# A change to a kernel

A Trainium2 kernel in Tile for eight cores. Each change is traced through the code before it is run; then its result is given, and at the end why.

## The inputs

From the reference program:

~~~python
D_MODEL = 1024
BATCH = 1
SEQ = 512
DEPTH = 1
CHUNK = 64
QUERY_BLOCK = 128
HEAD_DIM = 64
SB_HEADS = 8
RW_HEADS = 8
BRANCH_WIDTH = 512
N_BRANCHES = 2
DECAY_LORA = 64
ICLR_LORA = 64
GATE_LORA = 160
D_FF = 2816
CONV_WIDTH = 3
NORM_EPS = 1e-6
GN_EPS = 64e-5
SB_COLS = 3 * BRANCH_WIDTH
RW_COLS = 3 * BRANCH_WIDTH + DECAY_LORA + ICLR_LORA + GATE_LORA
GATE_COLS = N_BRANCHES * D_MODEL
IN_COLS = SB_COLS + RW_COLS + GATE_COLS
kernel_name = "stickbreak_rwkv7_gated_hybrid"
_drawn_inputs = setup_float32
def setup_float32(seed: int = 0) -> dict:
    key = jax.random.key(0)
    ks = jax.random.split(key, 26)
    L = DEPTH
    def nrm(k, shape, scale):
        return scale * jax.random.normal(k, shape, jnp.float32)
    def gain(k, shape):
        return 1.0 + 0.02 * jax.random.normal(k, shape, jnp.float32)
    return {
        "x": jax.random.normal(ks[0], (BATCH, SEQ, D_MODEL), jnp.float32),
        "attn_norm_g": gain(ks[1], (L, D_MODEL)),
        "w_in": nrm(ks[2], (L, D_MODEL, IN_COLS), D_MODEL ** -0.5),
        "q_norm_g": gain(ks[3], (L, HEAD_DIM)),
        "k_norm_g": gain(ks[4], (L, HEAD_DIM)),
        "rwkv_shift_mu": jax.random.uniform(ks[5], (L, RW_COLS), jnp.float32),
        "decay_base": jax.random.uniform(ks[6], (L, BRANCH_WIDTH), jnp.float32, minval=-6.0, maxval=1.0),
        "decay_up": nrm(ks[7], (L, DECAY_LORA, BRANCH_WIDTH), 0.5 * DECAY_LORA ** -0.5),
        "iclr_base": jax.random.uniform(ks[8], (L, BRANCH_WIDTH), jnp.float32, minval=-1.0, maxval=1.0),
        "iclr_up": nrm(ks[9], (L, ICLR_LORA, BRANCH_WIDTH), 0.5 * ICLR_LORA ** -0.5),
        "out_gate_up": nrm(ks[10], (L, GATE_LORA, BRANCH_WIDTH), GATE_LORA ** -0.5),
        "key_k": 0.85 + 0.02 * jax.random.normal(ks[11], (L, BRANCH_WIDTH), jnp.float32),
        "key_a": gain(ks[12], (L, BRANCH_WIDTH)),
        "bonus_rk": nrm(ks[13], (L, RW_HEADS, HEAD_DIM), 0.1),
        "group_norm_w": gain(ks[14], (L, BRANCH_WIDTH)),
        "group_norm_b": nrm(ks[15], (L, BRANCH_WIDTH), 0.02),
        "branch_gate_b": nrm(ks[16], (L, N_BRANCHES, D_MODEL), 0.02),
        "w_branch": nrm(ks[17], (L, N_BRANCHES, BRANCH_WIDTH, D_MODEL), BRANCH_WIDTH ** -0.5),
        "w_out": nrm(ks[18], (L, D_MODEL, D_MODEL), D_MODEL ** -0.5),
        "ffn_norm_g": gain(ks[19], (L, D_MODEL)),
        "w_ffn_up": nrm(ks[20], (L, D_MODEL, 2 * D_FF), D_MODEL ** -0.5),
        "ffn_conv_w": nrm(ks[21], (L, CONV_WIDTH, 2 * D_FF), CONV_WIDTH ** -0.5),
        "ffn_conv_b": nrm(ks[22], (L, 2 * D_FF), 0.02),
        "w_ffn_down": nrm(ks[23], (L, D_FF, D_MODEL), D_FF ** -0.5),
    }
def setup_float32(seed=0):
    import zlib
    import numpy as np
    out = dict(_drawn_inputs(seed))
    spreads = {}
    factors = {'attn_norm_g': 3.549,
     'q_norm_g': 200.0,
     'k_norm_g': 200.0,
     'decay_up': 7.688,
     'key_k': 200.0,
     'key_a': 8.0,
     'group_norm_w': 185.15,
     'group_norm_b': 191.933,
     'branch_gate_b': 8.0,
     'ffn_norm_g': 21.847,
     'ffn_conv_b': 22.493}
    for name, (base, spread) in spreads.items():
        noise = np.random.default_rng([zlib.crc32(name.encode()), seed]).standard_normal(out[name].shape)
        drawn = base * np.exp(spread * noise) if base else spread * noise
        out[name] = __import__('jax').numpy.asarray(drawn.astype(out[name].dtype))
    for name, factor in factors.items():
        out[name] = (out[name] * factor).astype(out[name].dtype)
    return out
def setup_inputs():
    return {k: jnp.asarray(v).astype(jnp.bfloat16) for k, v in setup_float32(0).items()}
~~~

## The kernel

This version passes the check below. Parts that the changes do not touch are left out, as marked.

~~~python
from contextlib import ExitStack
import numpy as np
import ml_dtypes
import concourse.bass as bass
import concourse.tile as tile
from concourse import mybir
GROUPS = [list(range(8))]
AF = mybir.ActivationFunctionType
ALU = mybir.AluOpType
BF = mybir.dt.bfloat16
F32 = mybir.dt.float32
NORM_EPS = 1e-6
GN_EPS = 64e-5
DECAY_SCALE = float(np.exp(-0.5))
NEG = -1.0e30
WARM0 = 7
WARM0B = 9
WARM1 = 4
WARM2 = 2
WARM3 = 1
ORDER = """
r_wa r_k r_ksh r_u r_r r_n r_v s_qkP r_E s_qkA r_A1 s_pg0:0
# ... lines 23 to 76 left out
def kernel(tc, ins, outs):
    nc = tc.nc
    V, A, G, T = nc.vector, nc.scalar, nc.gpsimd, nc.tensor
    mm = T.matmul
# ... lines 81 to 83 left out
    NCT = ctab.shape[1]
    NC1 = coff["EARLY"]
    with ExitStack() as es:
        P = es.enter_context(tc.sbuf_pool(name="sb", bufs=1))
        WK = es.enter_context(tc.sbuf_pool(name="wk", bufs=2))
        es2 = ExitStack()
        PR = es2.enter_context(tc.psum_pool(name="pr", bufs=4))
        PB = es2.enter_context(tc.psum_pool(name="pb", bufs=3))
        es.enter_context(tc.manual_schedule(engines={mybir.EngineType.Activation, mybir.EngineType.SP, mybir.EngineType.PE, mybir.EngineType.DVE, mybir.EngineType.Pool}))
        def ps(name):
            return PR.tile([128, 512], F32, name=name, tag="bank")
        def pl(name):
            return PR.tile([128, 512], F32, name=name, tag="long", bufs=1)
        def pb(name):
            return PB.tile([128, 512], F32, name=name, tag="bank")
        def copy2(i, out, in_):
            if i == 0:
                V.tensor_copy(out=out, in_=in_)
            else:
                A.copy(out, in_)
        xs = P.tile([64, 1024], BF, name="xs")
        nc.sync.dma_start(out=xs[:], in_=ins["x"][0])
        rg8 = P.tile([8, 128], BF, name="rg8")
        nc.sync.dma_start(out=rg8[:], in_=ins["attn_norm_g"][0].rearrange("(k p) -> k p", p=128))
        ct = P.tile([128, NC1], BF, name="ct")
        nc.sync.dma_start(out=ct[:], in_=cdram[:, 0:NC1])
        ct2 = P.tile([128, NCT - NC1], BF, name="ct2")
        def C(n):
            o, w = coff[n]
            return ct[:, o:o + w] if o < NC1 else ct2[:, o - NC1:o - NC1 + w]
        ident = C("ident")
        wi = ins["w_in"][0].rearrange("(k p) c -> p k c", p=128)
        mu = ins["rwkv_shift_mu"]
        w_wa = P.tile([128, 8, 128], BF, name="w_wa")
        nc.sync.dma_start(out=w_wa[:], in_=wi[:, :, 3072:3200])
        rb = P.tile([4, 128], BF, name="rb")
        ra = P.tile([10, 64], BF, name="ra")
        w_rw = P.tile([128, 3, 8, 64], BF, name="w_rw")
        dup_w = P.tile([128, 64], BF, name="dup_w")
        nc.sync.dma_start(out=ra[0:3, :], in_=mu[0, 0:1536].rearrange("(i c) -> i c", i=3)[:, bass.ds(pid * 64, 64)])
        rows = ("decay_base", "iclr_base", "key_k", "key_a", "bonus_rk", "group_norm_w", "group_norm_b")
        one = P.tile([128, 512], BF, name="one")
        G.memset(one[:], 1.0)
        G.memset(rb[:], 0.0)
        epsn = P.tile([128, 1], F32, name="epsn")
        G.memset(epsn[:], NORM_EPS)
        H = P.tile([128, 8, 8, 64], BF, name="H", tag="H")
# ... lines 131 to 136 left out
        epsg = P.tile([128, 1], F32, name="epsg")
        G.memset(epsg[:], GN_EPS)
        rst = P.tile([128, 256], F32, name="rst")
        G.memset(rst[:], 1.0)
        G.memset(rst[:].rearrange("p (c t) -> p c t", t=64)[:, :, 0:1], 0.0)
        zero = P.tile([128, 128], BF, name="zero")
        G.memset(zero[:], 0.0)
        zero128 = zero[:]
        for i in range(7):
            G.dma_start(out=ra[3 + i:4 + i, :], in_=ins[rows[i]][0, 0:1, :] if i == 4 else ins[rows[i]][0:1, :])
        pwm = pl("pwm")
        for i in range(WARM0):
# ... lines 149 to 151 left out
        junk = P.tile([64, 1024], BF, name="junk", tag="nla")
        ss = P.tile([64, 1], F32, name="ss")
        ss2 = P.tile([64, 2], F32, name="ss2")
# ... lines 155 to 157 left out
        rs1 = P.tile([64, 1], F32, name="rs1")
# ... lines 159 to 161 left out
        hn = P.tile([64, 1024], BF, name="hn", tag="nlb")
# ... lines 163 to 165 left out
        cG = P.tile([128, 8], F32, name="cG")
        V.tensor_copy(out=cG[:], in_=pg8[:].bitcast(BF)[:, 0:8])
        hl = P.tile([128, 8, 64], BF, name="hl")
# ... lines 169 to 172 left out
        def gather(cc, dst, src, make):
            for i in range(2):
                ks = slice(4 * i, 4 * i + 4)
                make(ks)
                inc = cc.remote_dma_broadcast_einops(dst[:, :, ks, :].rearrange("p r k t -> p r (k t)"), src[:, ks, :].rearrange("p k t -> p (k t)"), remote_sem=cc.sems[i], repeat="R p f -> S p R f")
                cc.wait_inc(cc.sems[i], inc, acquire=[dst[:, :, ks, :]])
        gather(cc1, H, hl, lambda ks: V.tensor_tensor(hl[:, ks], ptb[:, ks], cG[:, ks].unsqueeze(2).to_broadcast([128, 4, 64]), ALU.mult))
        es1.close()
        def hold(tile_ap, src_ap):
            G.tensor_copy(out=tile_ap, in_=src_ap)
# ... lines 183 to 188 left out
        OB = P.tile([128, 8, 64], BF, name="OB")
# ... lines 190 to 193 left out
        xT = P.tile([128, 8, 64], BF, name="xT")
# ... lines 195 to 199 left out
        cB = P.tile([128, 4], F32, name="cB")
        V.tensor_copy(out=cB[:], in_=pc[:].bitcast(BF)[:, 0:4])
        omB = P.tile([128, 3], F32, name="omB")
        V.tensor_scalar(omB[:], cB[:, 0:3], -1.0, 1.0, ALU.mult, ALU.add)
        qkg = P.tile([128, 1], F32, name="qkg")
        V.tensor_copy(out=qkg[:], in_=cB[:, 3:4])
        V.tensor_scalar(qkg[0:64, :], cB[0:64, 3:4], 0.125, None, ALU.mult)
        w_sb = P.tile([128, 8, 128], BF, name="w_sb")
# ... lines 208 to 210 left out
        w_g = P.tile([128, 8, 128], BF, name="w_g")
        nc.sync.dma_start(out=w_g[:], in_=wi[:, :, 3200:3328])
        w_vg = P.tile([128, 8, 96], BF, name="w_vg")
        nc.sync.dma_start(out=w_vg[:, :, 0:64], in_=wi[:, :, bass.ds(pid * 64 + 1024, 64)])
        nc.sync.dma_start(out=w_vg[:, :, 64:96], in_=wi[:, :, 3328:3360])
        w_pg = P.tile([128, 2, 8, 128], BF, name="w_pg")
        for i in range(2):
            nc.sync.dma_start(out=w_pg[:, i], in_=wi[:, :, bass.ds(pid * 128 + (3360 + 1024 * i), 128)])
        ogu = P.tile([128, 2, 64], BF, name="ogu")
        nc.sync.dma_start(out=ogu[:, 0, :], in_=ins["out_gate_up"][0, 0:128, :])
        nc.sync.dma_start(out=ogu[64:96, 1, :], in_=ins["out_gate_up"][0, 128:160, :])
        rc = P.tile([34, 128], BF, name="rc")
# ... lines 223 to 227 left out
        for i in range(3):
            n = 128 if i < 2 else 96
            for t in range(3):
                nc.sync.dma_start(out=rc[10 + i * 6 + 2 * t:12 + i * 6 + 2 * t, 0:n], in_=cw[t, :, bass.ds(pid * 352 + 128 * i, n)])
            nc.sync.dma_start(out=rc[28 + 2 * i:30 + 2 * i, 0:n], in_=cbb[0, :, bass.ds(pid * 352 + 128 * i, n)])
        w_br = P.tile([128, 8, 1024], BF, name="w_br", tag="w_br")
        for n in range(2):
            nc.sync.dma_start(out=w_br[64 * n:64 * n + 64], in_=ins["w_branch"][0, n].rearrange("(h c) d -> c h d", c=64))
        w_o = P.tile([128, 8, 1024], BF, name="w_o", tag="w_o")
        nc.sync.dma_start(out=w_o[:], in_=ins["w_out"][0].rearrange("(k p) d -> p k d", p=128))
        w_up = P.tile([128, 2, 8, 352], BF, name="w_up")
# ... lines 239 to 241 left out
        w_dn = P.tile([128, 3, 1024], BF, name="w_dn")
        nc.sync.dma_start(out=w_dn[:, 0:2, :], in_=ins["w_ffn_down"][0, 0:256, :].rearrange("(k p) d -> p k d", p=128))
        nc.sync.dma_start(out=w_dn[0:96, 2, :], in_=ins["w_ffn_down"][0, 256:352, :])
        def proj_full(dst, w):
            for k in range(8):
                mm(dst, w[:, k, :], H[:, :, k, :], start=k == 0, stop=k == 7)
        def proj_packed(dst, w):
            for k in range(8):
                for h in range(2):
                    mm(dst[64 * h:64 * h + 64, 0:256], w[:, k, :], H[:, 4 * h:4 * h + 4, k, :], start=k == 0, stop=k == 7)
        j2 = lambda t: t[:].rearrange("p (j t) -> p j t", j=2)
        c4 = lambda t: t[:].rearrange("p j (c t) -> p (j c) t", t=64)
        def two(ap, n):
            return ap.unsqueeze(1).to_broadcast([128, 2, n])
        def v256(p):
            return p[:].rearrange("p (j c) -> p j c", j=2)
        def v128(p, o=0):
            return p[:, o:o + 256].rearrange("p (j c) -> p j c", j=2)
        cA = P.tile([128, 10], F32, name="cA")
        MU_R, MU_K, MU_V, DB, IB, KK, KA, BRK, GW, GB = [cA[:, i:i + 1] for i in range(10)]
        omA = P.tile([128, 3], F32, name="omA")
        omKA = P.tile([128, 1], F32, name="omKA")
# ... lines 264 to 273 left out
        def r_wa():
            pwa = [ps("pwa0"), ps("pwa1")]
            a = WK.tile([128, 513], F32, name="shf", tag="shf")
            G.memset(a[:, 0:1], 0.0)
            r.xwa = P.tile([128, 512], BF, name="xwa")
# ... lines 279 to 282 left out
            for h in range(2):
                c = slice(256 * h, 256 * h + 256)
                A.activation(a[:, 256 * h + 1:256 * h + 257], pwa[h][:, 0:256], AF.Copy, scale=cB[:, 0:1])
                V.scalar_tensor_tensor(r.xwa[:, c], pwa[h][:, 0:256], omB[:, 0:1], a[:, c], ALU.mult, ALU.add)
            for h in range(2):
                c = slice(256 * h, 256 * h + 256)
                A.activation(r.xwa[0:64, c], r.xwa[0:64, c], AF.Tanh)
        def r_k():
            r.pk = ps("prk")
            proj_packed(r.pk, w_rw[:, 1])
        def shift_a(pp, i):
            a = WK.tile([128, 257], F32, name="shp", tag="shp")
            G.memset(a[0:64, 0:1], 0.0)
            A.activation(a[:, 1:257], pp[:, 0:256], AF.Copy, scale=cA[:, i:i + 1])
            A.activation(a[64:128, 0:1], pp[0:64, 255:256], AF.Copy, scale=cA[0:64, i:i + 1])
            return a
        def shift_v(pp, i, a, out):
            V.scalar_tensor_tensor(out, pp[:, 0:256], omA[:, i:i + 1], a[:, 0:256], ALU.mult, ALU.add)
        def r_ksh():
            a = WK.tile([128, 257], F32, name="shp", tag="shp")
            G.memset(a[0:64, 0:1], 0.0)
            V.tensor_scalar(a[:, 1:257], r.pk[:, 0:256], MU_K, None, ALU.mult)
            V.tensor_scalar(a[64:128, 0:1], r.pk[0:64, 255:256], cA[0:64, 1:2], None, ALU.mult)
            r.xk = P.tile([128, 256], F32, name="xk", tag="xk")
            shift_v(r.pk, 1, a, r.xk[:])
        def r_u():
# ... lines 309 to 314 left out
            r.sg = P.tile([128, 256], F32, name="sg", tag="sg")
            A.activation(r.sg[:], pu[:, 0:256], AF.Sigmoid, bias=DB)
            r.ic = P.tile([128, 256], F32, name="ic")
            A.activation(r.ic[:], pic[:, 0:256], AF.Sigmoid, bias=IB)
            r.ls = P.tile([128, 256], F32, name="ls", tag="ls")
            V.tensor_tensor_scan(r.ls[:], rst[:], r.sg[:], 0.0, ALU.mult, ALU.add)
            r.lm = P.tile([128, 256], F32, name="lm", tag="lm")
            V.tensor_tensor(r.lm[:], r.ls[:], r.sg[:], ALU.subtract)
            r.ksq = P.tile([128, 256], BF, name="ksq")
            A.activation(r.ksq[:], r.xk[:], AF.Square, scale=KK)
            A.preload_act_table_set(SET6)
        def r_r():
            r.pr = ps("prr")
            proj_packed(r.pr, w_rw[:, 0])
        def r_n():
            pn = ps("pn")
            mm(pn[:, 0:256], C("bd"), r.ksq[:], start=True, stop=True)
            r.rn = P.tile([128, 256], F32, name="rn", tag="rn")
            V.tensor_scalar(r.rn[:], pn[:, 0:256], 1e-24, None, ALU.max)
        def r_v():
            r.pv = pb("prv")
            proj_packed(r.pv, w_rw[:, 2])
        def r_E():
            A.activation(r.rn[:], r.rn[:], AF.Ln)
            A.activation(r.rn[:], r.rn[:], AF.Exp, scale=-0.5)
            E1 = P.tile([128, 256], F32, name="E1")
            E2 = P.tile([128, 256], F32, name="E2")
            E3 = P.tile([128, 256], F32, name="E3", tag="E3")
# ... lines 343 to 346 left out
            r.xr = P.tile([128, 256], F32, name="xr")
            kk = P.tile([128, 256], F32, name="kk", tag="kk")
            V.scalar_tensor_tensor(kk[:], r.xk[:], KK, r.rn[:], ALU.mult, ALU.mult)
            r.AR = P.tile([128, 2, 256], BF, name="AR")
            r.Bt = P.tile([128, 2, 128], BF, name="Bt")
            r.Kt = P.tile([128, 2, 128], BF, name="Kt")
            r.Bh = P.tile([128, 2, 128], BF, name="Bh")
            r.Kh = P.tile([128, 2, 128], BF, name="Kh")
            bb = P.tile([128, 256], F32, name="bb", tag="bb")
# ... lines 356 to 358 left out
            fk = P.tile([128, 256], F32, name="fk", tag="fk")
            G.tensor_scalar(fk[:], r.ic[:], KA, omKA[:], ALU.mult, ALU.add)
            r.k2 = P.tile([128, 256], F32, name="k2")
# ... lines 362 to 364 left out
        def r_E2():
            V.tensor_tensor(r.AR[:, :, 128:256], j2(r.xr), j2(r.E2), ALU.mult)
            V.tensor_tensor(r.Kt[:], j2(r.k2), j2(r.E1), ALU.mult)
        def r_X():
            a = shift_a(r.pv, 2)
            r.xv = P.tile([128, 256], BF, name="xv")
            shift_v(r.pv, 2, a, r.xv[:])
        def r_G():
            E4 = r.E2[:].rearrange("p (c t) -> p c t", t=64)[:, :, 63:64]
            e4b = E4.to_broadcast([128, 4, 64])
            G.tensor_tensor(c4(r.Bh), c4(r.Bt), e4b, ALU.mult)
            G.tensor_tensor(c4(r.Kh), c4(r.Kt), e4b, ALU.mult)
            e4s = P.tile([64, 8], F32, name="e4s")
            for h in range(2):
                G.tensor_copy(out=e4s[:, 4 * h:4 * h + 4], in_=E4[64 * h:64 * h + 64, :, 0])
            r.Dg = P.tile([64, 8, 64], BF, name="Dg")
            G.tensor_tensor(r.Dg[:], ident[0:64, 0:64].unsqueeze(1).to_broadcast([64, 8, 64]), e4s[:].unsqueeze(2).to_broadcast([64, 8, 64]), ALU.mult)
            r.rk = P.tile([128, 256], BF, name="rk")
            G.tensor_tensor(r.rk[:], r.xr[:], r.k2[:], ALU.mult)
# ... lines 384 to 386 left out
        def r_A1():
            pa = [pl("pa0"), ps("pa1")]
            for j in range(2):
                for h in range(2):
                    hs = slice(64 * h, 64 * h + 64)
                    mm(pa[h][:, 128 * j:128 * j + 128], r.AR[hs, j, 0:128], r.Bt[hs, j, :], start=True, stop=True)
            for j in range(2):
                for h in range(2):
                    hs = slice(64 * h, 64 * h + 64)
                    mm(pa[h][:, 256 + 128 * j:384 + 128 * j], r.Bt[hs, j, :], r.AR[hs, j, 0:128], start=True, stop=True)
            msk = C("sl8su8").rearrange("p (u c) -> p u c", u=2).unsqueeze(2).to_broadcast([128, 2, 2, 128])
            for h in range(2):
                n8 = P.tile([128, 2, 2, 128], BF, name="n8%d" % h, tag="n8%d" % h)
                V.tensor_tensor(n8[:], pa[h][:].rearrange("p (u j c) -> p u j c", u=2, j=2), msk, ALU.mult)
                it = P.tile([128, 2, 128], BF, name="it%d" % h)
# ... lines 402 to 404 left out
        def r_nb():
            for h in (1, 0):
                nt = P.tile([128, 2, 128], BF, name="nt%d" % h)
                V.tensor_tensor(nt[:], v128(r.pb[h], 256), two(C("su64iu64")[:, 0:128], 128), ALU.mult)
                gt = P.tile([128, 2, 128], BF, name="gt%d" % h)
                G.tensor_tensor(gt[:], nt[:], two(ident, 128), ALU.subtract)
                r.GT[h] = gt
        def r_A2():
            p = [ps("pb%d" % h) for h in range(2)]
            for j in range(2):
                for h in range(2):
                    hs = slice(64 * h, 64 * h + 64)
                    mm(p[h][:, 128 * j:128 * j + 128], r.Bt[hs, j, :], r.AR[hs, j, 128:256], start=True, stop=True)
            for h in range(2):
                nb = P.tile([128, 2, 128], BF, name="nb%d" % h)
                V.tensor_tensor(nb[:], v128(p[h]), two(C("su64iu64")[:, 128:256], 128), ALU.mult)
                r.NB[h] = nb
        def r_nk():
            p = [ps("pkm%d" % h) for h in range(2)]
            for j in range(2):
                for h in range(2):
                    hs = slice(64 * h, 64 * h + 64)
                    mm(p[h][:, 256 * j:256 * j + 256], r.Kt[hs, j, :], r.AR[hs, j, :], start=True, stop=True)
            for h in range(2):
                nk = P.tile([128, 2, 256], BF, name="nk%d" % h)
                V.tensor_tensor(nk[:], B2(p[h][:]), two(C("su64iu64"), 256), ALU.mult)
                r.NK[h] = nk
        r.IS, r.X4T, r.IQ, r.X, r.Z = [[None] * 2 for _ in range(5)]
        def r_s(h):
            p = ps("s%d" % h)
            v = v256(p)
            n8 = r.N8[h]
            for j in range(2):
                mm(v[:, j, 0:128], n8[:, 1, j, :], n8[:, 0, j, :], start=True, stop=True)
                mm(v[:, j, 128:256], n8[:, 0, j, :], n8[:, 1, j, :], start=True, stop=True)
            t = P.tile([128, 2, 256], BF, name="is%d" % h, tag="is%d" % h)
            V.tensor_tensor(t[:].rearrange("p j (u c) -> p (j u) c", u=2), p[:].rearrange("p (a c) -> p a c", c=128), ident.unsqueeze(1).to_broadcast([128, 4, 128]), ALU.add)
            r.IS[h] = t
        def r_q(h):
# ... lines 444 to 450 left out
            iq = P.tile([128, 2, 128], BF, name="iq%d" % h)
            V.tensor_tensor(iq[:], v[:, :, 128:256], two(C("ident2"), 128), ALU.add)
            x4 = P.tile([128, 2, 128], BF, name="x4%d" % h)
            A.copy(x4[:], v[:, :, 0:128])
            r.X4T[h], r.IQ[h] = x4, iq
        def r_x8(h):
            p = ps("x8%d" % h)
            v = v256(p)
            for j in range(2):
                mm(v[:, j, 0:128], r.X4T[h][:, j, :], r.IQ[h][:, j, :], start=True, stop=True)
                mm(v[:, j, 128:256], r.IQ[h][:, j, :], r.X4T[h][:, j, :], start=True, stop=True)
            x = P.tile([128, 2, 256], BF, name="x8%d" % h, tag="x8%d" % h)
            V.tensor_copy(out=x[:, :, 0:128], in_=v[:, :, 0:128])
            A.copy(x[:, :, 128:256], v[:, :, 128:256])
            r.X[h] = x
        def r_tok():
# ... lines 467 to 474 left out
            r.Vt = P.tile([128, 2, 128], BF, name="Vt")
            A.copy(r.Vt[:], v)
            r.Rt = [P.tile([128, 2, 128], BF, name="Rt%d" % h) for h in range(2)]
            for h in range(2):
                A.copy(r.Rt[h][:, :, 0:64], patb[:, :, 64 * h:64 * h + 64])
        def r_z(m, h):
            p = ps("z%d" % h)
            v = v128(p)
            for j in range(2):
                mm(v[:, j, :], r.GT[h][:, j, :], r.X[h][:, j, 0:128], start=True, stop=True)
            z = P.tile([128, 2, 128], BF, name="z%d_%d" % (m, h))
            V.tensor_copy(out=z[:], in_=v)
            r.Z[h] = z
        def r_x(m, h):
# ... lines 489 to 492 left out
            for j in range(2):
                if not last:
                    mm(v[:, j, 0:128], C("ident2"), x[:, j, 0:128], start=True, stop=False)
                    mm(v[:, j, 0:128], x[:, j, 128:256], r.Z[h][:, j, :], start=False, stop=True)
                mm(v[:, j, 128:256], C("ident2"), x[:, j, 128:256], start=True, stop=False)
                mm(v[:, j, 128:256], r.Z[h][:, j, :], x[:, j, 128:256], start=False, stop=True)
            y = P.tile([128, 2, 256], BF, name="x%d_%d" % (m, h))
            if last:
                V.tensor_tensor(y[:, :, 128:256], v[:, :, 128:256], two(C("m%d" % m)[:, 128:256], 128), ALU.mult)
            else:
                for u in (slice(0, 128), slice(128, 256)):
                    V.tensor_tensor(y[:, :, u], v[:, :, u], two(C("m%d" % m)[:, u], 128), ALU.mult)
            r.X[h] = y
        def r_av():
            pp = ps("pav")
            for h in range(2):
                v = B2(pp[:, 128 * h:128 * h + 128])
                for j in range(2):
                    mm(v[:, j, :], r.NK[h][:, j, 0:128], r.Vt[:, j, 64 * h:64 * h + 64], start=True, stop=True)
            for h in range(2):
                A.copy(r.Rt[h][:, :, 64:128], B2(pp[:, 128 * h:128 * h + 128]))
        def r_tk():
            pp = ps("ptm")
            tk = P.tile([128, 2, 2, 128], BF, name="tk")
            v = pp[:].bitcast(BF)[:, 0:512].rearrange("p (a j c) -> p a j c", a=2, j=2)
            for a, src in ((0, r.Bh), (1, r.Kh)):
                for j in range(2):
                    T.transpose(v[:, a, j, :], src[:, j, :], ident)
            V.tensor_copy(out=tk[:], in_=v)
            r.Bk, r.Kk = tk[:, 0], tk[:, 1]
        r.Q, r.Er, r.WP = [[None] * 2 for _ in range(3)]
        def r_qq(h):
            p = ps("qq%d" % h)
            v = v128(p)
            for j in range(2):
                mm(v[:, j, :], r.X[h][:, j, 128:256], r.Rt[h][:, j, :], start=True, stop=True)
            q = P.tile([128, 2, 128], BF, name="q%d" % h)
            V.tensor_copy(out=q[:], in_=v)
            r.Q[h] = q
        def r_ee(h):
            p = ps("ee%d" % h)
            v = v128(p)
            for j in range(2):
                mm(v[:, j, :], ident, r.Rt[h][:, j, :], start=True, stop=False)
                mm(v[:, j, :], r.GT[h][:, j, :], r.Q[h][:, j, :], start=False, stop=True)
            e = P.tile([128, 2, 128], BF, name="e%d" % h)
            V.tensor_copy(out=e[:], in_=v)
            r.Er[h] = e
        def r_wp(h):
            p = ps("wp%d" % h)
            v = v128(p)
            for j in range(2):
                mm(v[:, j, :], ident, r.Q[h][:, j, :], start=True, stop=False)
                mm(v[:, j, :], r.X[h][:, j, 128:256], r.Er[h][:, j, :], start=False, stop=True)
            w = P.tile([128, 2, 128], BF, name="wp%d" % h)
            V.tensor_copy(out=w[:], in_=v)
            r.WP[h] = w
        r.pm = [None] * 2
        r.MT, r.GG = [None] * 2, [None] * 2
        def r_kv():
            r.pm = [ps("mg0"), ps("mg1")]
            for i in range(4):
                h, j = i // 2, i % 2
                for c in range(2):
                    cs = slice(64 * c, 64 * c + 64)
                    o = 256 + 64 * i
                    mm(r.pm[c][0:64, o:o + 64], r.Kk[cs, j, 64 * h:64 * h + 64], r.Vt[cs, j, 64 * h:64 * h + 64], start=i == 0, stop=True, skip_group_check=True)
        def r_mg():
            for i in range(4):
                h, j = i // 2, i % 2
                for c in range(2):
                    cs = slice(64 * c, 64 * c + 64)
                    p = r.pm[c]
                    mm(p[0:64, 64 * i:64 * i + 64], r.WP[h][cs, j, 0:64], r.Bk[cs, j, 64 * h:64 * h + 64], start=False, stop=True, skip_group_check=True)
            for i in range(4):
                h, j = i // 2, i % 2
                for c in range(2):
                    cs = slice(64 * c, 64 * c + 64)
                    p = r.pm[c]
                    o = 256 + 64 * i
                    mm(p[0:64, o:o + 64], r.Bk[cs, j, 64 * h:64 * h + 64], r.WP[h][cs, j, 64:128], start=False, stop=True, skip_group_check=True)
            for c in range(2):
                p = r.pm[c]
                mt = P.tile([64, 4, 64], BF, name="mt%d" % c)
                gg = P.tile([64, 4, 64], F32, name="gg%d" % c, tag="bb" if c == 0 else "fk")
# ... lines 578 to 580 left out
        def r_y1():
            r.py = pl("py")
            for h in range(2):
                hs = slice(64 * h, 64 * h + 64)
                for j in range(2):
                    mm(r.py[hs, 128 * j:128 * j + 128], r.Vt[:, j, hs], r.NK[h][:, j, 128:256], start=j == 0, stop=True, skip_group_check=True)
        def r_qt():
# ... lines 588 to 593 left out
            r.QT = P.tile([64, 512], BF, name="QT", tag="qks")
            V.tensor_copy(out=r.QT[:], in_=pq[0:64, :])
            for h in range(2):
                hs = slice(64 * h, 64 * h + 64)
                for j in range(2):
                    mm(r.py[hs, 128 * j:128 * j + 128], r.WP[h][:, j, 64:128], r.NB[h][:, j, :], start=False, stop=True, skip_group_check=True)
        r.St = [None] * 8
        def r_ch(ch):
            i, c = ch // 2, ch % 2
            t = P.tile([64, 64], BF, name="st%d" % (ch + 1))
            if ch == 0:
                V.tensor_copy(out=t[:], in_=r.GG[0][:, 0, :])
            else:
                p = ps("chain")
                mm(p[0:64, 0:64], r.MT[c][:, i, :], r.St[ch][:], start=True, stop=True)
# ... lines 609 to 611 left out
            if nx > 0:
                h, j, c = nx // 4, (nx // 2) % 2, nx % 2
                hs = slice(64 * h, 64 * h + 64)
                mm(r.py[hs, 128 * j + 64 * c:128 * j + 64 * c + 64], r.St[nx][:], r.QT[:, 64 * nx:64 * nx + 64], start=False, stop=True, skip_group_check=True)
        def r_bo():
            brkm = P.tile([128, 128], BF, name="brkm")
            G.tensor_scalar(brkm[:], C("bd"), BRK, None, ALU.mult)
            pbo = ps("pbo")
            mm(pbo[:, 0:256], brkm[:], r.rk[:], start=True, stop=True)
            r.t1 = P.tile([128, 256], F32, name="t1", tag="lm")
            V.tensor_tensor(r.t1[:], pbo[:, 0:256], r.xv[:], ALU.mult)
            r.t2 = P.tile([128, 256], F32, name="t2", tag="rn")
            G.tensor_scalar(r.t2[:], r.t1[:], GB, None, ALU.add)
            G.tensor_tensor(r.t2[:], r.t2[:], s.gate[:], ALU.mult)
        def r_fin():
# ... lines 627 to 629 left out
            ysq = P.tile([128, 256], BF, name="ysq")
# ... lines 631 to 634 left out
            rg = P.tile([128, 256], F32, name="rg", tag="sg")
            A.activation(rg[:], pv[:, 0:256], AF.Ln, scale=1.0 / 64, bias=epsg[:])
            A.activation(rg[:], rg[:], AF.Exp, scale=-0.5)
            yn = P.tile([128, 256], F32, name="yn", tag="kk")
            V.tensor_tensor(rg[:], rg[:], s.gwg[:], ALU.mult)
            V.tensor_tensor(yn[:], r.py[:, 0:256], rg[:], ALU.mult)
            r.orw = P.tile([128, 512], BF, name="orw")
            for h in range(2):
                hs = slice(64 * h, 64 * h + 64)
                V.tensor_tensor(r.orw[64:128, 256 * h:256 * h + 256], yn[hs, :], r.t2[hs, :], ALU.add)
        def up_branch(n):
            ns = slice(64 * n, 64 * n + 64)
            for oc in range(8):
                for k in range(8):
                    mm(r.ups[n][:, oc, :], w_br[ns, k, 128 * oc:128 * oc + 128], OB[ns, k, :], start=oc == 0 and k == 0, stop=True, skip_group_check=True)
        def r_up():
            r.ups = [ps("up%d" % n)[:].rearrange("p (c t) -> p c t", c=8) for n in range(2)]
            pw2 = ps("pw2")
            for i in range(WARM3):
                mm(pw2[:], one[:, 0:128], one[:], start=True, stop=True)
            up_branch(0)
        def r_prs():
            V.tensor_tensor(r.prs[:], r.ups[0], GA[0][:], ALU.mult)
        def r_eg():
            p = r.pg1
            eg = P.tile([128, 512], F32, name="eg", tag="ug")
            V.tensor_scalar(eg[:], p[:], s.cC[:, 9:10], -80.0, ALU.add, ALU.max)
            A.activation(eg[:], eg[:], AF.Exp, scale=-1.0)
            A.activation(eg[:], eg[:], AF.Ln, bias=1.0)
            A.activation(s.gsd[1][:], eg[:].rearrange("p (r t) -> p r t", r=8), AF.Exp, scale=-1.0)
        def proj_half(dst, w, half):
            for k in range(4 * half, 4 * half + 4):
                mm(dst, w[:, k, :], H[:, :, k, :], start=k == 0, stop=k == 7)
        def s_qkP():
            s.pqk = pb("pqk")
            proj_full(s.pqk[:], w_sb)
        def s_qkA():
            s.qks = P.tile([128, 512], BF, name="qks", tag="qks")
            A.activation(s.qks[:], s.pqk[:], AF.Square)
            s.qk0 = P.tile([128, 512], F32, name="qk0")
            A.activation(s.qk0[:], s.pqk[:], AF.Copy, scale=qkg[:])
        def s_nrm():
            pms = pb("pms")
            mm(pms[:], C("bd"), s.qks[:], start=True, stop=True)
            s.qr = P.tile([128, 512], F32, name="qr", tag="qr")
            A.activation(s.qr[:], pms[:], AF.Ln, scale=1.0 / 64, bias=epsn[:])
            A.activation(s.qr[:], s.qr[:], AF.Exp, scale=-0.5)
        def s_qT():
            s.qT = P.tile([64, 512], BF, name="qT")
            G.tensor_tensor(s.qT[:], s.qk0[0:64, :], s.qr[0:64, :], ALU.mult)
        def s_kT():
            s.kT = P.tile([64, 512], BF, name="kT")
            G.tensor_tensor(s.kT[:], s.qk0[64:128, :], s.qr[64:128, :], ALU.mult)
        def shift_full(pp, rows, c, out):
            a = WK.tile([128, 513], F32, name="shf", tag="shf")
            b = WK.tile([128, 512], F32, name="shg", tag="shg", bufs=1)
            G.memset(a[rows, 0:1], 0.0)
            A.activation(a[rows, 1:513], pp[rows, :], AF.Copy, scale=cB[rows, c:c + 1])
            A.activation(b[rows, :], pp[rows, :], AF.Copy, scale=omB[rows, c:c + 1])
            G.tensor_tensor(out, a[rows, 0:512], b[rows, :], ALU.add)
        def s_vg(half):
            if half == 0:
                s.pg1 = pb("pg1")
            proj_half(s.pg1[0:96, :], w_vg, half)
            if half == 1:
                s.vTs = P.tile([64, 512], BF, name="vTs", tag="vTs")
                A.copy(s.vTs[:], s.pg1[0:64, :])
                s.xg1 = P.tile([128, 512], F32, name="xg1", tag="xg1")
                shift_full(s.pg1, slice(64, 96), 2, s.xg1[64:96, :])
        def s_g(half):
            if half == 0:
                s.pg0 = pb("pg0")
            proj_half(s.pg0[:], w_g, half)
            if half == 1:
                s.xg0 = P.tile([128, 512], F32, name="xg0", tag="xg0")
                shift_full(s.pg0, slice(0, 128), 1, s.xg0[:])
        def s_vS():
            pvs = pb("pvs")
            pvv = pvs[:].bitcast(BF)[:, 0:256].rearrange("p (s c) -> p s c", s=4)
            for st in range(4):
                T.transpose(pvv[:, st, :], s.vTs[:, 128 * st:128 * st + 128], ident[0:64, 0:64])
            s.vS = P.tile([128, 4, 64], BF, name="vS")
            A.copy(s.vS[:], pvv)
        def s_zz():
            s.za, s.zb, s.zc = pb("za"), pb("zb"), pb("zc")
            s.zT = [s.za[:], s.zb[:, 0:384], s.zc[:, 0:256], s.zb[:, 384:512]]
            for b in range(4):
                mm(s.zT[b], s.kT[:, 128 * b:128 * b + 128], s.qT[:, 128 * b:512], start=b < 3, stop=True, skip_group_check=b == 3)
                mm(s.zT[b][:, 0:128], ident, C("maskneg"), start=False, stop=True, skip_group_check=True)
            s.tri = P.tile([128, 128], F32, name="tri")
            G.tensor_copy(out=s.tri[:], in_=C("ntri"))
            s.nones = P.tile([128, 128], F32, name="nones")
            G.memset(s.nones[:], -1.0)
        def s_sp():
            A.preload_act_table_set(SET24)
            na = P.tile([128, 512], F32, name="nla", tag="nla")
            nb = P.tile([128, 512], F32, name="nlb", tag="nlb")
            ncc = P.tile([128, 256], F32, name="nlc")
            A.activation(nb[:], s.zb[:], AF.Softplus)
            A.activation(ncc[:], s.zc[:, 0:256], AF.Softplus)
            A.activation(na[:], s.za[:], AF.Softplus)
            s.nl = [na[:], nb[:, 0:384], ncc[:], nb[:, 384:512]]
        def s_C(i):
            nl = s.nl
            if i == 0:
                s.u1 = P.tile([128, 256], F32, name="u1s")
                s.u0 = P.tile([128, 384], F32, name="u0s")
                G.tensor_tensor(s.u1[:, 128:256], nl[2][:, 128:256], nl[3], ALU.add)
                G.tensor_copy(out=s.u1[:, 0:128], in_=nl[2][:, 0:128])
                G.tensor_tensor(s.u0[:, 128:384], nl[1][:, 128:384], s.u1[:], ALU.add)
                G.tensor_copy(out=s.u0[:, 0:128], in_=nl[1][:, 0:128])
            b, w, src = [(3, 0, nl[3]), (2, 1, nl[3]), (2, 0, nl[2]), (1, 1, s.u1[:]), (1, 0, nl[1]), (0, 0, nl[0]), (0, 1, s.u0[:])][i]
            mm(s.zT[b][:, 128 * w:], s.nones[:] if w else s.tri[:], src, start=False, stop=True, skip_group_check=True)
        def s_e():
            wa = P.tile([128, 512], BF, name="wa", tag="x80")
            wb = P.tile([128, 512], BF, name="wb", tag="x81")
            wc = P.tile([128, 256], BF, name="wc")
            A.activation(wb[:], s.zb[:], AF.Exp)
            A.activation(wc[:], s.zc[:, 0:256], AF.Exp)
            A.activation(wa[:], s.za[:], AF.Exp)
            A.preload_act_table_set(SET6)
            s.wT = [wa[:], wb[:, 0:384], wc[:], wb[:, 384:512]]
        def s_av():
            po = pb("po")
            for b in range(4):
                mm(po[0:64, 128 * b:512], s.vS[:, b, :], s.wT[b], start=b == 0, stop=b == 3)
            s.osb = P.tile([64, 512], BF, name="osb", tag="vTs")
            V.tensor_copy(out=s.osb[:], in_=po[0:64, :])
        def s_cc():
            pcc = ps("pcc")
            T.transpose(pcc[:].bitcast(BF)[:, 0:34], rc[:], ident[0:34, 0:34])
            s.cC = P.tile([128, 34], F32, name="cC")
            V.tensor_copy(out=s.cC[:], in_=pcc[:].bitcast(BF)[:, 0:34])
            s.hb = P.tile([128, 2], F32, name="hb")
            V.tensor_scalar(s.hb[:], s.cC[:, 8:10], 0.5, None, ALU.mult)
            s.gsl = P.tile([128, 2, 512], BF, name="gsl")
            s.gsd = [P.tile([128, 8, 64], BF, name="gsd%d" % n, tag="gsd%d" % n) for n in range(2)]
            r.prs = P.tile([128, 8, 64], BF, name="prs")
        def gate_out(n, p):
            A.activation(s.gsl[:, n, :], p[:], AF.Tanh, scale=0.5, bias=s.hb[:, n:n + 1])
            G.tensor_scalar(s.gsd[n][:], s.gsl[:, n, :].rearrange("p (r t) -> p r t", r=8), 0.5, 0.5, ALU.mult, ALU.add)
        def s_pg0(half):
            if half == 0:
                s.ppg0 = pb("ppg0")
            proj_half(s.ppg0[:], w_pg[:, 0], half)
            if half == 1:
                s.ug = P.tile([128, 512], F32, name="ug", tag="ug")
                A.copy(s.ug[:], s.ppg0[:])
        def s_t0():
            A.preload_act_table_set(SET0)
            t0 = P.tile([128, 512], BF, name="t0")
            A.activation(t0[:], s.xg0[:], AF.Tanh, scale=0.5)
            t1g = P.tile([128, 512], BF, name="t1g")
            A.activation(t1g[64:96, :], s.xg1[64:96, :], AF.Tanh, scale=0.5)
            gate_out(0, s.ug)
            s.sg0 = P.tile([128, 512], BF, name="sg0")
            s.sg1 = P.tile([128, 512], BF, name="sg1")
            G.tensor_scalar(s.sg0[:], t0[:], 0.5, 0.5, ALU.mult, ALU.add)
            G.tensor_scalar(s.sg1[64:96, :], t1g[64:96, :], 0.5, 0.5, ALU.mult, ALU.add)
        def s_gate():
            pgt = pb("pgt")
            for h in range(2):
                o = pgt[64 * h:64 * h + 64, 0:256]
                mm(o, ogu[:, 0, :], s.sg0[:, 256 * h:256 * h + 256], start=True, stop=False)
                mm(o, ogu[64:96, 1, :], s.sg1[64:96, 256 * h:256 * h + 256], start=False, stop=True)
            s.gate = P.tile([128, 256], F32, name="gate", tag="E3")
            V.tensor_copy(out=s.gate[:], in_=pgt[:, 0:256])
            s.gwg = P.tile([128, 256], F32, name="gwg", tag="ls")
            G.tensor_scalar(s.gwg[:], s.gate[:], GW, None, ALU.mult)
        GA = [P.tile([128, 8, 64], BF, name="GA%d" % n) for n in range(2)]
        def x_O():
            r.cc = es3.enter_context(tc.collective(replica_groups=GROUPS, shared_outs=[OB[:], GA[0][:], GA[1][:]], sems=4))
            send(0, OB[0:64], s.osb[:].rearrange("p (r t) -> p r t", r=8), "R p S t -> S p R t")
        def send(i, dst, src, pat):
            inc = r.cc.remote_dma_broadcast_einops(dst, src, remote_sem=r.cc.sems[i], rearrange=pat)
            r.cc.wait_inc(r.cc.sems[i], inc, acquire=[dst])
        es3 = ExitStack()
        def x_R():
            send(1, OB[64:128], r.orw[64:128, :].rearrange("p (r t) -> p r t", r=8), "R p S t -> S p R t")
        def x_G(n):
            send(2 + n, GA[n][:], s.gsd[n][:], "R p S f -> S p R f")
            if n == 1:
                es3.close()
        steps = {f.__name__: f for f in (r_wa, r_k, r_ksh, r_u, r_r, r_n, r_v, r_E, r_E2, r_X, r_G, r_A1, r_nb, r_A2, r_nk, r_s, r_q, r_x8, r_tok, r_z, r_x, r_av, r_tk, r_qq, r_ee, r_wp, r_kv, r_mg, r_y1, r_qt, r_ch, r_bo, r_fin, r_up, r_prs, r_eg, s_qkP, s_qkA, s_nrm, s_qT, s_kT, s_vg, s_g, s_vS, s_zz, s_sp, s_C, s_e, s_av, s_cc, s_pg0, s_t0, s_gate, x_O, x_R, x_G)}
        for step in ORDER.split():
            name, *args = step.split(":")
            steps[name](*[int(a) for a in args])
        cC = s.cC
        pr = P.tile([128, 8, 64], BF, name="pr", tag="gsd")
        mx = P.tile([128, 8, 64], BF, name="mx", tag="xk")
        up_branch(1)
        p2 = [ps("p2"), ps("p2")]
        x2 = P.tile([128, 8, 64], F32, name="x2", tag="qr")
        xsq = P.tile([128, 8, 64], BF, name="xsq", tag="n80")
        for g in range(2):
            gs = slice(4 * g, 4 * g + 4)
            V.tensor_tensor(pr[:, gs], r.ups[1][:, gs], GA[1][:, gs], ALU.mult)
            V.tensor_tensor(mx[:, gs], pr[:, gs], r.prs[:, gs], ALU.add)
            for i in range(2):
                for oc in range(4 * i, 4 * i + 4):
                    for k in range(4 * g, 4 * g + 4):
                        mm(p2[i][:, 64 * (oc % 4):64 * (oc % 4) + 64], w_o[:, k, 128 * oc:128 * oc + 128], mx[:, k, :], start=oc % 4 == 0 and k == 0, stop=True, skip_group_check=True)
        for i in range(2):
            gs = slice(4 * i, 4 * i + 4)
            V.tensor_tensor(x2[:, gs], p2[i][:, 0:256].rearrange("p (c t) -> p c t", c=4), xT[:, gs], ALU.add)
            A.activation(xsq[:, gs], x2[:, gs], AF.Square)
        pm = ps("pm")
        for k in range(8):
            mm(pm[:, 0:64], C("ones"), xsq[:, k, :], start=k == 0, stop=k == 7)
        r2 = P.tile([128, 64], F32, name="r2")
        A.activation(r2[:], pm[:, 0:64], AF.Ln, scale=1.0 / 1024, bias=epsn[:])
        A.activation(r2[:], r2[:], AF.Exp, scale=-0.5)
        A.preload_act_table_set("silu_and_others")
        x2g = P.tile([128, 8, 64], F32, name="x2g", tag="xg0")
        V.tensor_tensor(x2g[:], x2[:], cC[:, 0:8].unsqueeze(2).to_broadcast([128, 8, 64]), ALU.mult)
        h2 = P.tile([128, 8, 64], BF, name="h2", tag="n81")
        H2 = P.tile([128, 8, 8, 64], BF, name="H2", tag="H")
        with tc.collective(replica_groups=GROUPS, shared_outs=[H2[:]], sems=2) as cc2:
            gather(cc2, H2, h2, lambda ks: V.tensor_tensor(h2[:, ks], x2g[:, ks], r2[:].unsqueeze(1).to_broadcast([128, 4, 64]), ALU.mult))
        x2b = P.tile([128, 8, 64], BF, name="x2b", tag="is0")
        A.copy(x2b[:], x2[:])
        pxt = ps("pxt")
        pxv = pxt[:].bitcast(BF)
        for k in range(8):
            T.transpose(pxv[0:64, 128 * k:128 * k + 128], x2b[:, k, :], ident)
        x2t = P.tile([64, 1024], BF, name="x2t", tag="xg1")
        V.tensor_copy(out=x2t[:], in_=pxv[0:64, :])
        pwm = ps("pwm2")
        for i in range(WARM1):
            mm(pwm[:], x2b[:, 0:2, :].rearrange("p k t -> p (k t)"), one[:], start=True, stop=True)
        es2.close()
        PF = es.enter_context(tc.psum_pool(name="pf", bufs=6))
        PD = es.enter_context(tc.psum_pool(name="pd", bufs=2))
        act = P.tile([128, 3, 512], BF, name="act")
        pf = [[PF.tile([128, 512], F32, name="pf", tag="f") for hf in range(2)] for i in range(3)]
        part = P.tile([128, 4, 1024], BF, name="part", tag="w_br")
        fins = [P.tile([64, 8, 256], BF, name="fin%d" % q) for q in range(4)]
        res = P.tile([64, 8, 128], BF, name="res")
        ex = P.tile([128, 4, 8, 128], BF, name="ex", tag="w_o")
        sh = [P.tile([128, 128], BF, name="sh%d" % q) for q in range(4)]
        def up(hh, i, hf, ks):
            n = 128 if i < 2 else 96
            c = 256 * hh
            for k in ks:
                mm(pf[i][hf][0:n, c:c + 256], w_up[:, hf, k, 128 * i:128 * i + n], H2[:, 4 * hh:4 * hh + 4, k, :], start=k == 0, stop=k == 7)
        cc = es.enter_context(tc.collective(replica_groups=GROUPS, shared_outs=[ex[:], res[:]] + [f[:] for f in fins], sems=9))
        inc = cc.remote_dma_broadcast_einops(res[:], x2t[:], remote_sem=cc.sems[8], rearrange="R (S p) (f n) -> S (p f) R n", sizes={"S": 8, "f": 8})
        cc.wait_inc(cc.sems[8], inc, acquire=[res[:]])
        for i, hf in ((0, 0), (0, 1), (1, 0)):
            up(0, i, hf, range(4))
        def ffn(hh, i):
            c = 256 * hh
            n = 128 if i < 2 else 96
            uu = [None] * 2
            for hf in range(2):
                p = pf[i][hf]
                up(hh, i, hf, range(4 if hh == 0 and 2 * i + hf < 3 else 0, 8))
                c0 = 10 + 6 * i + hf
                u = WK.tile([128, 256], F32, name="u%d" % hf, tag="u%d" % hf)
                A.activation(u[0:n, :], p[0:n, c:c + 256], AF.Identity, scale=cC[0:n, c0 + 4:c0 + 5], bias=cC[0:n, 28 + 2 * i + hf:29 + 2 * i + hf])
                for d in (1, 2):
                    lo = d if hh == 0 else 0
                    V.scalar_tensor_tensor(u[0:n, lo:256], p[0:n, c + lo - d:c + 256 - d], cC[0:n, c0 + 4 - 2 * d:c0 + 5 - 2 * d], u[0:n, lo:256], ALU.mult, ALU.add)
                uu[hf] = u
            sl = WK.tile([128, 256], F32, name="sl", tag="sl")
            A.activation(sl[0:n, :], uu[0][0:n, :], AF.Silu)
            G.tensor_tensor(act[0:n, i, c:c + 256], sl[0:n, :], uu[1][0:n, :], ALU.mult)
        def down(q, fq=None):
            for c in range(2):
                if c == 1 and fq is not None:
                    finish(fq)
                p = (PD if q < 2 else PF).tile([128, 512], F32, name="pd", tag="d" if q < 2 else "f")
                cs = slice(512 * c, 512 * c + 512)
                ts = slice(128 * q, 128 * q + 128)
                for i in range(3):
                    n = 128 if i < 2 else 96
                    mm(p[:], act[0:n, i, ts], w_dn[0:n, i, cs], start=i == 0, stop=i == 2)
                copy2(c, part[:, q, cs], p[:])
            inc = 0
            for o in range(2):
                os = slice(64 * o, 64 * o + 64)
                inc += cc.remote_dma_broadcast_einops(ex[os, q], part[os, q], remote_sem=cc.sems[q], rearrange="R (S p) (f n) -> S (p f) R n", sizes={"S": 8, "f": 8})
            cc.wait_inc(cc.sems[q], inc, acquire=[ex[:, q]])
        def finish(q):
            p = (PD if q < 2 else PF).tile([128, 512], F32, name="pd", tag="d" if q < 2 else "f")
            for r in range(8):
                mm(p[:, 0:128], ident, ex[:, q, r, :], start=r == 0, stop=r == 7)
            for o in range(2):
                os = slice(64 * o, 64 * o + 64)
                V.tensor_tensor(sh[q][os, :], p[os, 0:128], res[:, 2 * q + o, :], ALU.add)
            fin = fins[q][:]
            inc = cc.remote_dma_broadcast_einops(fin, sh[q][:], remote_sem=cc.sems[4 + q], repeat="R (p e) n -> S p R (e n)", sizes={"e": 2})
            cc.wait_inc(cc.sems[4 + q], inc, acquire=[fin])
            for o in range(2):
                t0 = 128 * q + 64 * o
                nc.sync.dma_start(out=outs[0][0, t0:t0 + 64, :].rearrange("(r t) (f n) -> (t f) r n", r=8, f=4), in_=fins[q][32 * o:32 * o + 32])
        for i in range(3):
            ffn(0, i)
        ffn(1, 0)
        ffn(1, 1)
        down(0)
        ffn(1, 2)
        down(1, 0)
        down(2)
        finish(1)
        down(3)
        finish(2)
        finish(3)
~~~

## The check

Each version is built for the chip and then run in the instruction-level simulator with its race detector on. The run must end, and the outputs must be finite and agree with the reference within bounds. A version can fail by a data race, a semaphore race, a deadlock, NaN or inf, wrong values, a read of memory that it has not written, or a refusal by the build. The simulator fills memory that was never written with NaN and refuses most reads of bytes that still belong to an earlier tile. Tile gives a tile its slot at its first write; tiles of one tag take their slots in the order in which the code first writes them, while other ready work may be reordered; a deadlock over slots is found when the kernel is built.

## Change 1, to the kernel above

~~~diff
--- before.py
+++ after.py
@@ -900,23 +900,29 @@
             A.activation(sl[0:n, :], uu[0][0:n, :], AF.Silu)
             G.tensor_tensor(act[0:n, i, c:c + 256], sl[0:n, :], uu[1][0:n, :], ALU.mult)
         def down(q, fq=None):
-            for c in range(2):
-                if c == 1 and fq is not None:
+            ts = slice(128 * q, 128 * q + 128)
+            ps = [(PD if q < 2 else PF).tile([128, 512], F32, name="pd", tag="d" if q < 2 else "f") for c in range(2)]
+            def part_mm(c, i):
+                n = 128 if i < 2 else 96
+                mm(ps[c][:], act[0:n, i, ts], w_dn[0:n, i, 512 * c:512 * c + 512], start=i == 0, stop=i == 2)
+            if fq is None:
+                order = [(c, i) for c in range(2) for i in range(3)]
+            else:
+                order = [(0, 0), (0, 1), (1, 0), (1, 1), None, (0, 2), (1, 2)]
+            for o in order:
+                if o is None:
                     finish(fq)
-                p = (PD if q < 2 else PF).tile([128, 512], F32, name="pd", tag="d" if q < 2 else "f")
-                cs = slice(512 * c, 512 * c + 512)
-                ts = slice(128 * q, 128 * q + 128)
-                for i in range(3):
-                    n = 128 if i < 2 else 96
-                    mm(p[:], act[0:n, i, ts], w_dn[0:n, i, cs], start=i == 0, stop=i == 2)
-                copy2(c, part[:, q, cs], p[:])
+                    continue
+                part_mm(*o)
+                if o[1] == 2:
+                    copy2(o[0], part[:, q, 512 * o[0]:512 * o[0] + 512], ps[o[0]][:])
             inc = 0
             for o in range(2):
                 os = slice(64 * o, 64 * o + 64)
                 inc += cc.remote_dma_broadcast_einops(ex[os, q], part[os, q], remote_sem=cc.sems[q], rearrange="R (S p) (f n) -> S (p f) R n", sizes={"S": 8, "f": 8})
             cc.wait_inc(cc.sems[q], inc, acquire=[ex[:, q]])
         def finish(q):
-            p = (PD if q < 2 else PF).tile([128, 512], F32, name="pd", tag="d" if q < 2 else "f")
+            p = (PD if q in (1, 2) else PF).tile([128, 512], F32, name="pd", tag="d" if q in (1, 2) else "f")
             for r in range(8):
                 mm(p[:, 0:128], ident, ex[:, q, r, :], start=r == 0, stop=r == 7)
             for o in range(2):
~~~

### Trace

1. The hunks, in order.
 - `down(q, fq)`, head: `ts` moves to the top. Two PSUM tiles are requested together in a local list `ps`, with tag "d" for q < 2 and tag "f" otherwise. A helper `part_mm(c, i)` issues one matmul.
 - `down`, order: with `fq is None` the six matmuls run c-major. With `fq` set they run as (0,0), (0,1), (1,0), (1,1), `finish(fq)`, (0,2), (1,2). Each `copy2` follows the i == 2 matmul of its column half.
 - `down`, removed: the per-c tile, `cs`, and `finish` placed between the two halves.
 - `finish(q)`: tag "d" from PD for q in (1, 2), and tag "f" from PF for q in (0, 3). Before, it was "d" for q < 2.
 - No semaphore index, SBUF tile or shape is altered.

2. Names. Does the local `ps` break the outer `def ps(name)`? The new `ps` is local to `down`. `finish` and `ffn` do not call `ps`, and the last outer call is `pwm = ps("pwm2")`, before `es2.close()`. `for o in order` ends before `for o in range(2)` reuses `o`, and `inc = 0` is set after the loop. `part_mm` reads `ps` and `ts`, both bound before its first call. `copy2(o[0], ...)` gives c = 0 to VectorE and c = 1 to ScalarE, as before. Nothing is unbound.

3. Coverage. For `fq is None` the list is (0,0), (0,1), (0,2), (1,0), (1,1), (1,2). For `fq = 0` the non-None entries are the same six pairs. Each c gets i = 0 with start, i = 1 with neither flag, and i = 2 with stop. The columns `512 * c:512 * c + 512` equal the old `cs`, and n is 128, 128, 96. Both halves of `part[:, q]` are copied before the sends that read `part[os, q]`. The sums are the same.

4. Interleaved accumulation in `down(1, 0)`. Two groups are open while `finish(0)` opens a third. Can a start clear another group's bits? The Trainium skill's PSUM page says a first matmul clears the written-bits of the whole 2 KiB bank over the quadrants it writes, and only that bank. `[128, 512]` F32 is 2048 bytes per partition, exactly one bank.
 - `ps[0]` and `ps[1]` are two live tiles of tag "d" with two buffers, so they occupy two banks.
 - `finish(0)` takes a tile of PF, a third bank.
 - Hence (1,0) with start leaves the bits of `ps[0]` alone, and (0,2) without start still adds to (0,0) + (0,1).
 Would the check object to several open groups? The printed passing code opens three at once with no `skip_group_check`: `for i, hf in ((0, 0), (0, 1), (1, 0)): up(0, i, hf, range(4))` sets start at k = 0, and stop comes only at k = 7 inside `ffn`. Open groups in separate banks are therefore accepted.

5. Slots of tag "d" (2 buffers), in first-write order: d0c0, d0c1, d1c0, d1c1, fin1, fin2.
 - `down(0)`: slot 0, slot 1.
 - `down(1, 0)`: (0,0) first writes d1c0, which needs a slot released by one of the two copies in `down(0)`, on VectorE or on ScalarE. Then (1,0) writes d1c1, which needs the other one released. Both copies stand earlier in the code.
 - `finish(1)`, after `down(2)`: needs one of the two slots, released by the copies after (0,2) and (1,2), which are earlier.
 - `finish(2)`: needs the other slot or that of fin1, whose readers are also earlier.
 Had `finish(0)` stayed on "d", it would have asked for a third slot with both held by open groups and copies standing behind it. The second hunk moves exactly that tile to "f", so that cycle does not arise.

6. Slots of tag "f" (6 buffers). The six `pf` tiles are first written in the order (0,0), (0,1), (1,0), (1,1), (2,0), (2,1). After them come fin0, d2c0, d2c1, d3c0, d3c1 and fin3, six more.
 - fin0 is now first written inside `down(1, 0)`. By then `ffn(1, 0)`, `ffn(1, 1)` and `ffn(1, 2)` have all been issued, so every reader of every `pf` tile (the Identity activation and two `scalar_tensor_tensor` per tile) is ahead.
 - The new tile can take the slot of `pf[0][0]` once those readers finish.
 - d2c0 to fin3 then fit in the other five. If they instead reuse fin0's slot, its two VectorE adds are also ahead of `down(2)`.
 A later read of a `pf` tile would keep its slot held. Is any `pf` tile read after `ffn(1, 2)`? `up` and `ffn` are not called again. No `pf` slot is held by a later read.

7. Which activations do the moved matmuls read? `down(1)` uses `ts` = 128:256, which is `act[.., c:c + 256]` with c = 0, written by `ffn(0, 0..2)`. For i = 2 only rows 0:96 are read, matching n = 96. `down(0)` already read those three planes in columns 0:128. All producers come earlier in code, and Tile orders the write and the read.

8. Engine order in `down(1, 0)`.
 - TensorE: four matmuls, eight of `finish(0)`, two matmuls.
 - VectorE: two adds of `finish(0)`, then the copy of c = 0; before, that copy came ahead of the adds.
 - ScalarE: the copy of c = 1 last, as before.
 Can the later copy form a cycle? The eight matmuls wait for `ex[:, 0]`, guarded by `cc.wait_inc(cc.sems[0], ...)` from `down(0)`. Its senders need only `part[os, 0]`, complete in `down(0)`. The adds need those matmuls plus `res` on sem 8, sent before the FFN. The copy of c = 0 needs (0,2), which stands behind `finish(0)` on TensorE and needs neither the adds nor `fins[0]`. No edge returns.

9. Across cores. A core stalled in `finish(0)` waits on peers' quarter-0 sends, which no peer places behind its own `finish(0)`. The `fins[0]` wait on sem 4 needs every peer's `finish(0)`, and of the quarters those need quarter 0 only. The sends on sems 1 follow `finish(0)` both before and after the change. The collective call order is unchanged: q0, fin0, q1, q2, fin1, q3, fin2, fin3. Each quarter has its own sems q and 4 + q, so no increment meets another wait.

10. Bank conflicts. In the new order TensorE can write `ps[1]` or fin0 while VectorE still reads a `pf` or `ps[0]` bank. Those are different banks, and two live tiles never share one. The copy of `ps[0]` runs after (0,2) while TensorE does (1,2) in `ps[1]`'s bank. The adds read fin0's bank, whose next writer needs that tile's release. VectorE's add has one PSUM input (`p`) and one SBUF input (`res`), as is legal. Its quadrant starts are unchanged, because `finish` alters only the pool.

11. Weighing. Nothing found fails. The riskiest new access is the first write of fin0 in tag "f" while `ps[0]` and `ps[1]` hold half-finished sums. It is closed by `p = (PD if q in (1, 2) else PF)...`, which gives it a third bank, and by `ffn(1, 2)` standing before `down(1, 0)`. What is left is unseen builder behaviour. The forecast is that the version should pass.

Verdict before the run: it passes the check (chance of passing: 94 in 100).

### Result

The version passed the check.

## Why change 1 passed

A near version deadlocked:

~~~text
concourse.bass_interp.DeadlockException: Deadlock detected!
Tile pd_1403 (needed by I-1404, InstMatmult from kernel.py::927) is waiting for a slot of tag 'd' of pool 'pd' (bufs=2); all of that tag's slots are held by pd_1397, pd_1398.
If the tiles on a line above must be live at the same time, raise bufs= for their tag or give some of them another tag.
Core 0, ins I-1405, InstMatmult from kernel.py::927 deadlocked waiting for instruction I-1404, InstMatmult from kernel.py::927 to start in instruction I-1405
Core 0, ins I-1406, InstMatmult from kernel.py::927 deadlocked waiting for instruction I-1405, InstMatmult from kernel.py::927 to start in instruction I-1406
[cut]
~~~

From that version to this one:

~~~diff
--- before.py
+++ after.py
@@ -923,5 +923,5 @@
             cc.wait_inc(cc.sems[q], inc, acquire=[ex[:, q]])
         def finish(q):
-            p = (PD if q < 2 else PF).tile([128, 512], F32, name="pd", tag="d" if q < 2 else "f")
+            p = (PD if q in (1, 2) else PF).tile([128, 512], F32, name="pd", tag="d" if q in (1, 2) else "f")
             for r in range(8):
                 mm(p[:, 0:128], ident, ex[:, q, r, :], start=r == 0, stop=r == 7)
~~~

The place most likely to break is the accumulator of `finish(0)`, which now runs between (1, 1) and (0, 2) inside `down(1, 0)`. By then (0, 0) and (1, 0) have first-written both tiles of `ps`, so both slots of tag "d" hold open sums. Their releases stand behind `copy2`, which needs the i == 2 matmuls, and those follow `finish(fq)`.

The near version kept `tag="d" if q < 2 else "f"` in `finish`. A third "d" tile then waited for a slot, and the message says so: `pd_1403` waits on tag 'd' with `bufs=2`, held by `pd_1397` and `pd_1398`. By the hunk below, line 927 is the matmul in `finish`, so `pd_1403` is a tile of `finish`. The numbers fit fin0: the holders were made as a pair, and 1399 to 1402 leave room for the four matmuls of `down(1, 0)` before `pd_1403` and I-1404.

The line `p = (PD if q in (1, 2) else PF).tile(...)` sends fin0 to tag "f", with six buffers. Its oldest holder, `pf[0][0]`, has its last reader in `ffn(1, 0)`, before `down(1, 0)`. The q = 1 and q = 2 tiles go to "d" after both `copy2` calls of `down(1, 0)`. Three banks also keep each start from clearing another sum's written-bits.

On a chip. No chip run of this version is shown, and a pass in the simulator leaves that open.

The trace in hindsight. The forecast was right. Step 5 decided it: it named the cycle that "d" would have made, which is the near version's message, and the hunk that avoids it. Step 6 closed the move to "f": six `pf` tiles, then six more, no `pf` read after `ffn(1, 2)`. Step 4 is sound: 512 F32 is 2048 bytes, one bank, and `up(0, i, hf, range(4))` leaves three groups open in the passing code. Step 8 is sound: the ScalarE copy of c = 1 stays last, and the VectorE copy of c = 0 did come ahead of the adds before the change. Step 6's count of readers holds for one `ffn` call: each `pf` tile is read in two calls, so six times in all, and all of them stand before `down(1, 0)`.

To carry over. When a change lets two PSUM accumulations stay open across a call that first-writes another tile, count the tag's slots at that call: under `manual_schedule`, if all of them are held and are released only through matmuls issued after the call, raise `bufs=`, give the extra tile another tag that has a slot free or whose holders are already done, or move the call.
